# A change to a kernel

A Trainium2 kernel in Tile. Each change is traced through the code before it is run; then its result is given, and at the end why.

## The inputs

From the reference program:

~~~python
D_MODEL = 1024
BATCH = 1
SEQ = 2048
DEPTH = 1
CHUNK = 64
N_MIXERS = 2
CONV_WIDTH = 3
N_HEADS = 16
HEAD_DIM = D_MODEL // N_HEADS
LEFT_CHUNKS = 8
BAND = (LEFT_CHUNKS + 1) * CHUNK
MAX_REL_DIST = 256
N_REL = 2 * MAX_REL_DIST + 1
D_FF = (((8 * D_MODEL + 2) // 3 + 255) // 256) * 256
N_CONV_LAYERS = (DEPTH + N_MIXERS - 1) // N_MIXERS
N_ATTN_LAYERS = DEPTH // N_MIXERS
N_ADA = 6
RMS_EPS = 1e-6
NEG_INF = -1e30
kernel_name = "hybrid_conv_chunkattn_sandwich_adaln"
_drawn_inputs = setup_inputs
def setup_inputs(seed: int = 0) -> dict:
    key = jax.random.key(seed)
    ks = jax.random.split(key, 14)
    f32 = jnp.float32
    sd = D_MODEL ** -0.5
    x = jax.random.normal(ks[0], (BATCH, SEQ, D_MODEL), f32)
    c = jax.random.normal(ks[1], (BATCH, D_MODEL), f32)
    ada_w = jax.random.normal(ks[2], (DEPTH, D_MODEL, N_ADA * D_MODEL), f32) * (0.5 * sd)
    ada_b = jax.random.normal(ks[3], (DEPTH, N_ADA * D_MODEL), f32) * 0.02
    norm_gains = 1.0 + 0.02 * jax.random.normal(ks[4], (DEPTH, 4, D_MODEL), f32)
    conv_w_in = jax.random.normal(ks[5], (N_CONV_LAYERS, D_MODEL, 3 * D_MODEL), f32) * sd
    conv_w = jax.random.normal(ks[6], (N_CONV_LAYERS, CONV_WIDTH, D_MODEL), f32) * (CONV_WIDTH ** -0.5)
    conv_w_out = jax.random.normal(ks[7], (N_CONV_LAYERS, D_MODEL, D_MODEL), f32) * sd
    attn_w_qkv = jax.random.normal(ks[8], (N_ATTN_LAYERS, D_MODEL, 3 * D_MODEL), f32) * sd
    attn_rel_bias = jax.random.normal(ks[9], (N_ATTN_LAYERS, N_HEADS, N_REL), f32) * 0.1
    attn_w_out = jax.random.normal(ks[10], (N_ATTN_LAYERS, D_MODEL, D_MODEL), f32) * sd
    ffn_w_gate_up = jax.random.normal(ks[11], (DEPTH, D_MODEL, 2 * D_FF), f32) * sd
    ffn_w_down = jax.random.normal(ks[12], (DEPTH, D_FF, D_MODEL), f32) * (D_FF ** -0.5)
    return {"x": x, "c": c, "ada_w": ada_w, "ada_b": ada_b, "norm_gains": norm_gains,
            "conv_w_in": conv_w_in, "conv_w": conv_w, "conv_w_out": conv_w_out,
            "attn_w_qkv": attn_w_qkv, "attn_rel_bias": attn_rel_bias, "attn_w_out": attn_w_out,
            "ffn_w_gate_up": ffn_w_gate_up, "ffn_w_down": ffn_w_down}
def setup_inputs(seed=0):
    import zlib
    import numpy as np
    out = dict(_drawn_inputs(seed))
    spreads = {}
    factors = {'norm_gains': 3.769}
    for name, (base, spread) in spreads.items():
        noise = np.random.default_rng([zlib.crc32(name.encode()), seed]).standard_normal(out[name].shape)
        drawn = base * np.exp(spread * noise) if base else spread * noise
        out[name] = __import__('jax').numpy.asarray(drawn.astype(out[name].dtype))
    for name, factor in factors.items():
        out[name] = (out[name] * factor).astype(out[name].dtype)
    return out
~~~

## The kernel

This version passes the check below. Parts that the changes do not touch are left out, as marked.

~~~python
from contextlib import ExitStack
from functools import partial
import numpy as np
import concourse.bass as bass
import concourse.tile as tile
from concourse import mybir
from concourse._compat import with_exitstack
F32 = mybir.dt.float32
F32R = mybir.dt.float32r
AF = mybir.ActivationFunctionType
ALU = mybir.AluOpType
P = 128
D = 1024
T = 2048
FF = 2816
KD = D // P
NF = FF // P
FH = NF // 2
EPS = 1e-6
CH = 512
NU = 2
SUBS = ((0, 4), (4, 4), (8, 3))
# ... lines 23 to 31 stand in the diff
@with_exitstack
def hybrid_conv_layer(
    ctx: ExitStack,
    tc: tile.TileContext,
    x: bass.AP,
# ... lines 37 to 43 stand in the diff
    w_out: bass.AP,
    w_gu: bass.AP,
    w_down: bass.AP,
    out: bass.AP,
):
    nc = tc.nc
    class Engine:
        def __init__(self, engine):
# ... lines 52 to 57 left out
    V, A, PE, G, SP = map(Engine, (nc.vector, nc.scalar, nc.tensor, nc.gpsimd, nc.sync))
    const = ctx.enter_context(tc.tile_pool(name="const", bufs=1))
    bigs, pairs, raws, sb = (ctx.enter_context(tc.tile_pool(name=n, bufs=1)) for n in ("bigs", "pairs", "raws", "sb"))
    dram = ctx.enter_context(tc.tile_pool(name="dram", bufs=1, space=bass.MemoryType.DRAM))
    ps = ctx.enter_context(tc.tile_pool(name="ps", bufs=1, space=bass.MemoryType.PSUM))
    def big(name, dt=F32):
        return bigs.tile([P, 4, CH], dt, tag="big", bufs=NBIG, name=name)
    def raw(name):
        return raws.tile([P, CH], F32, tag="raw", bufs=NRAW, name=name)
    def pair(name):
        return pairs.tile([P, 2, CH], F32, tag="wp", bufs=NWP, name=name)
    def tmp(name):
        return sb.tile([P, CH + 2], F32, tag="tmp", bufs=NTMP, name=name)
    def small(n, name):
        return sb.tile([P, n], F32, tag="small", bufs=16, name=name)
    def bank(name):
        return ps.tile([P, CH], F32, tag="mm", bufs=8, name=name)
    now = [0]
    waiting = []
    def later(slots, f):
        waiting.append((now[0] + slots, len(waiting), f))
    def run(gen):
        def step():
            n = next(gen, None)
# ... lines 82 to 89 left out
            for w in sorted(ready, key=lambda w: w[:2]):
                waiting.remove(w)
                w[2]()
    def spare_bank():
        s = slots[min(int(now[0]), len(slots) - 1)]
        return s.ph.kind in ("in", "gu") or s.op not in ("P1", "P2")
    vt = const.tile([P, 112 + 24], F32, name="vt")[:, :112]
    A.dma_start(vt, vec)
# ... lines 98 to 104 stand in the diff
    mean = const.tile([P, 1], F32, name="mean")
    V.memset(mean, 1.0 / D)
    mhalf = const.tile([P, 4], F32, name="mhalf")
# ... lines 108 to 124 stand in the diff
            half = slice(h * CH, (h + 1) * CH)
            row = raw(f"c{ms[0]}_{h}")
            SP.dma_start(row, c_row[:, half].to_broadcast((P, CH)))
            todo = [(m, n) for m in ms for n in range(KD)]
            tiles = {}
            def load(i, half=half, todo=todo, tiles=tiles):
# ... lines 131 to 137 stand in the diff
            yield pace
            A.activation(row, row, AF.Silu)
            load(2)
            yield pace
            for i, (m, n) in enumerate(todo):
                load(i + 3)
                t = tiles.pop(i)
                V.tensor_tensor_reduce(t, t, row, 1.0, 0.0, ALU.mult, ALU.add, col(s2[m, h], n))
                yield pace
        for m in ms:
            i, which = m // 3, m % 3
            t = small(KD, f"mf{m}")
            V.tensor_tensor(t, s2[m, 0], s2[m, 1], ALU.add)
            b = vt[:, VB + m * KD : VB + (m + 1) * KD]
            if which == 0:
                V.tensor_tensor(mB[i], t, b, ALU.add)
            else:
                V.tensor_tensor(t, t, b, ALU.add)
                g = VG + (2 * i + which - 1) * KD
                if which == 1:
                    V.scalar_tensor_tensor(mA[i], t, 1.0, vt[:, g : g + KD], ALU.add, ALU.mult)
                else:
                    V.tensor_tensor(mG[i], t, vt[:, g : g + KD], ALU.mult)
            yield 1
    def root(v, name):
        q = sb.tile([P, 4], F32, tag="q", bufs=8, name=name + "q")
        G.tensor_tensor(q, v, mhalf, ALU.pow)
        yield 1
        return q
    def at_once(gen):
        while True:
            try:
                next(gen)
            except StopIteration as e:
                return e.value
    def diagonal(q, name):
        dg = tmp(name + "d")
        for t in range(4):
            V.tensor_scalar(dg[:, t * P : (t + 1) * P], ident, q[:, t : t + 1], None, ALU.mult)
        return dg
    def spread(dg, name):
        ps_ = bank(name + "b")
        PE.matmul(ps_, one, dg[:, :CH], start=True, stop=True)
        rb = sb.tile([P, CH], F32, tag="rb", bufs=NRB, name=name + "r")
        A.copy(rb, ps_)
        return rb
    def spread_later(q, name, put, lag=4):
        dg = diagonal(q, name)
        yield lag
        put(spread(dg, name))
    def keep_row(q, name):
        row = scratch([CH], name + "w")
        later(8, lambda: A.dma_start(row.rearrange("(p t) -> p t", t=4), q))
        return row
    def repeat_later(row, name, put):
        rb = sb.tile([P, CH], F32, tag="rb", bufs=NRB, name=name + "r")
        SP.dma_start(rb, row.rearrange("(a n) -> a n", a=1).to_broadcast((P, CH)))
        yield 8
        put(rb)
    def norm_of_sums(acc, name):
        st = bank(name + "s")
        for t in range(4):
            PE.matmul(st[:, t : t + 1], acc[:, t * P : (t + 1) * P], mean, start=True, stop=True)
        v = small(4, name + "v")
        V.tensor_scalar(v, st[:, :4], EPS, None, ALU.add)
        yield 1
        return (yield from root(v, name))
    def norm_of_rows(g, name, put):
        s = [small(4, f"{name}a{i}") for i in range(2)]
        rows = [(t, i) for t in range(4) for i in range(2)]
        xr = {}
        def load(k):
            if k < len(rows):
                t, i = rows[k]
                xr[k] = raw(f"xr{g}{t}{i}")
                r0 = g * CH + t * P
                SP.dma_start(xr[k], x[r0 : r0 + P, i * CH : (i + 1) * CH])
        load(0)
        yield 2
        for k, (t, i) in enumerate(rows):
            load(k + 1)
            yield 2
            A.activation(xr[k], xr[k], AF.Square, scale=1.0 / 32.0, accum_out=s[i][:, t : t + 1])
        yield 1
        v = small(4, name + "v")
        V.tensor_tensor(v, s[0], s[1], ALU.add)
        V.tensor_scalar(v, v, EPS, None, ALU.add)
        yield 1
        q = yield from root(v, name)
# ... lines 227 to 230 left out
    ops = ("A11", "A12", "A22", "S1", "S2", "S3", "S4")
    y_d = [{o: scratch([P, 4, CH], f"y{u}{o}") for o in ops} for u in range(NU)]
    act_d = [{o: scratch([P, FH, CH], f"act{u}{o}") for o in ops} for u in range(NU)]
    z_d = [[scratch([P, KD, CH], f"z{u}{c}") for c in range(2)] for u in range(NU)]
    x1_d = [[scratch([P, KD, CH], f"x1{u}{c}") for c in range(2)] for u in range(NU)]
    z2_d = [[scratch([P, KD, CH], f"z2{u}{c}") for c in range(2)] for u in range(NU)]
    weights = {"in": w_in, "out": w_out, "gu": w_gu, "down": w_down}
    kept = {}
    def width(kind, grp):
        return P * (SUBS[grp // 4][1] if kind == "down" else 4)
    def load_block(kind, grp, b):
        n = width(kind, grp)
        t = raw(f"{kind}{grp}b{b}")
        SP.dma_start(t[:, :n], weights[kind][grp, b][:, :n])
        return t[:, :n]
    class Blocks:
        NEEDS = {"P1": ("11",), "P2": ("21",), "P7": ("12", "22"), "P6": ("12", "22", "11+")}
        AFTER = {"P5": ("P2", "P6")}
        FROM = {"11": 0, "12": 1, "22": 2, "21": 3, "11+": 0}
        def __init__(self, kind, grp):
            self.kind, self.grp, self.b, self.split, self.summed = kind, grp, {}, {}, set()
        def load(self, op):
            for i in self.NEEDS.get(op, ()):
                if i not in self.b:
                    self.b[i] = load_block(self.kind, self.grp, self.FROM[i])
        def sum(self, op):
# ... lines 257 to 263 stand in the diff
                V.tensor_tensor(b["21"], b["21"], b["11+"], ALU.subtract)
                V.tensor_tensor(b["11+"], b["22"], b["11+"], ALU.subtract)
        def operand(self, op):
            return self.b[{"P1": "11", "P2": "21", "P3": "22", "P4": "21", "P5": "11+", "P6": "11+", "P7": "12"}[op]]
    class Between(Blocks):
        TURN = ("P1", "P3", "P5", "P2", "P7", "P6", "P4")
        NEEDS = {"P1": ("11",), "P3": ("22",), "P5": ("12",), "P2": ("21",)}
        AFTER = {"P5": ("P1",), "P6": ("P5",), "P4": ("P2",)}
        def sum(self, op):
            b = self.b
            if op == "P5":
                V.tensor_tensor(b["11"], b["12"], b["11"], ALU.subtract)
            elif op == "P7":
                V.tensor_tensor(b["12"], b["22"], b["12"], ALU.subtract)
            elif op == "P6":
                V.tensor_tensor(b["11"], b["22"], b["11"], ALU.subtract)
            elif op == "P4":
                V.tensor_tensor(b["21"], b["21"], b["11"], ALU.subtract)
        def operand(self, op):
            return self.b[{"P1": "11", "P3": "22", "P5": "11", "P2": "21", "P7": "12", "P6": "11", "P4": "21"}[op]]
    class Single:
        AFTER = {}
        def __init__(self, kind, grp, cols):
            self.kind, self.grp, self.cols = kind, grp, cols
        def load(self, op):
            self.t = raw(f"{self.kind}{self.grp}{op}")[:, : self.cols.stop - self.cols.start]
            if op in ("P1", "P2", "P3"):
                src = weights[self.kind][self.grp, {"P1": 0, "P2": 3, "P3": 2}[op]]
            else:
                src = kept[self.kind, self.grp, op]
            SP.dma_start(self.t, src[:, self.cols])
# ... lines 295 to 298 left out
    def sums_later(kind, grps, pace):
        for grp in grps:
            n = width(kind, grp)
            def done(op, t, grp=grp, n=n):
                kept[kind, grp, op] = scratch([P, CH], f"k{kind}{grp}{op}")
                later(3, lambda: A.dma_start(kept[kind, grp, op][:, :n], t))
            b11, b12 = (load_block(kind, grp, b) for b in (0, 1))
            yield pace
            b22 = load_block(kind, grp, 2)
            yield pace
            G.tensor_tensor(b11, b12, b11, ALU.subtract)
            done("P5", b11)
            b21 = load_block(kind, grp, 3)
            yield pace
            G.tensor_tensor(b12, b22, b12, ALU.subtract)
            done("P7", b12)
            yield pace
            G.tensor_tensor(b22, b22, b11, ALU.subtract)
            done("P6", b22)
            yield pace
            G.tensor_tensor(b21, b21, b22, ALU.subtract)
            done("P4", b21)
            yield pace
    class Weight:
        def __init__(self, kind, grp, op, of, keep=False, ks=None, whole_words=False):
            self.whole_words = whole_words
            self.kind, self.grp, self.op, self.of, self.keep = kind, grp, op, of, keep
            self.key = (kind, grp, op)
            self.n = width(kind, grp)
            if ks:
                self.n = len(ks) * P
                self.of = Single(kind, grp, slice(ks[0] * P, (ks[-1] + 1) * P))
            elif of:
                of.split[op] = self
        def whole(self):
            if self.of is None:
                self.w = pair(f"{self.kind}{self.grp}{self.op}k")
                SP.dma_start(self.w[:, :, : self.n], kept[self.key][:, :, : self.n])
        def blocks(self):
            if self.of:
                self.of.load(self.op)
        def sums(self):
            if self.of:
                for op in self.of.AFTER.get(self.op, ()):
                    advance("low", self.of.split[op].place)
                self.of.sum(self.op)
        def high(self):
            if self.of:
                self.t = self.of.operand(self.op)
                if self.whole_words:
                    return
                self.w = pair(f"{self.kind}{self.grp}{self.op}")
                A.copy(self.w[:, 0, : self.n].bitcast(F32R), self.t)
# ... lines 352 to 358 stand in the diff
                    later(lag, lambda: E.dma_start(kept[self.key][:, :, :n], w[:, :, :n]))
    class Phase:
        def __init__(self, kind, u):
            self.kind, self.u, self.name = kind, u, f"{kind}{u}"
            self.A = {}
            if kind == "in":
                turn = ((0,), (1,), (2,), (3,)) if u == 0 else ((1,), (0, 2), (3,))
# ... lines 366 to 371 left out
    class Slot:
        def __init__(self, ph, n, op, sub=0):
            self.ph, self.n, self.op, self.sub = ph, n, op, sub
            self.g = ph.state[n]
            self.key, self.ks, subs = 0, range(4), 1
            if ph.kind == "down":
                self.key, self.ks, subs = sub, range(SUBS[sub][1]), len(SUBS)
            elif ph.kind == "out" and op in ("P1", "P2"):
                self.ks, subs = (range(3), range(3, 4))[sub], 2
            self.first, self.last = sub == 0, sub == subs - 1
            if ph.kind == "in":
                self.grp = 3 * self.g.i + "cCb".index(self.g.what)
            else:
                self.grp = sub * 4 + n if ph.kind == "down" else n
# ... lines 386 to 408 left out
    class Group:
        def __init__(self, ph, n, what, i):
            self.ph, self.n, self.what, self.i = ph, n, what, i
            self.name = f"{ph.name}{what}{i}"
            self.done = set()
        def dst(self, c):
# ... lines 415 to 419 left out
            if c == "22" and self.ph.name == "in0":
                return raw(f"{self.name}_{c}")
            t = tmp(f"{self.name}_{c}")
            setattr(self, "t" + c, t)
            return t[:, 2:]
        def act(self, tok):
            k, pos = self.i % FH, 2 * (self.i // FH)
            if k not in self.ph.y:
                self.ph.y[k] = big(f"{self.ph.name}a{k}")
            return self.ph.y[k][:, pos + tok, :]
        def after(self, op):
            if op == "P1":
                self.c11 = self.dst("11")
                A.copy(self.c11, self.pa)
            elif op == "P2":
                V.tensor_tensor(self.c11, self.pb, self.c11, ALU.add)
                self.ready("11")
            elif op == "P6":
                self.c21 = self.dst("21")
                A.copy(self.c21, self.pa)
            elif op == "P5":
                self.c22 = self.dst("22")
                A.copy(self.c22, self.pa)
# ... lines 443 to 454 left out
        def ready_c(self, c, lower=0):
# ... lines 456 to 543 left out
    def add_square(acc, key, z, name, E=G, lag=1, in_turn=True):
# ... lines 545 to 549 left out
        if key not in acc:
            acc[key] = tmp(name)
            square(acc[key])
        else:
            sq = tmp(name)
# ... lines 555 to 560 left out
    def sums(t, d, k, name, own=None):
        s1, s2, s4 = (tmp(f"{name}{i}")[:, :CH] for i in (1, 2, 4))
# ... lines 563 to 585 left out
    def high(t, kn, name):
        hi = big(name + "h", F32R)
        A.copy(hi[:, :kn, :], t[:, :kn, :])
        return hi
    def low(t, hi, kn, name=None):
        lo = big(name + "l", F32R) if name else t.bitcast(F32R)
# ... lines 592 to 597 left out
    class Features:
# ... lines 599 to 601 left out
        def load(self, *keys):
            for key in keys:
                self.t[key] = big(f"{self.ph.name}{key}")
                self.src(self.t[key], *self.place[key])
        def scale(self, key, k4s=range(4)):
            tok, kk = self.place[key]
            for k4 in k4s:
                scaled(self.t[key], self.i, kk, self.rb[tok], k4)
        def shift(self, key, k4s=range(4)):
            for k4 in k4s:
                shifted(self.t[key], self.i, self.place[key][1], k4)
        def s1(self):
            V.tensor_tensor(self.t["c"], self.t["c"], self.t["d"], ALU.add)
        def s4(self):
            V.tensor_tensor(self.t["b"], self.t["b"], self.t["a"], ALU.subtract)
        SOURCE = {"A11": "a", "A12": "b", "S3": "e", "S2": "a", "S1": "c", "S4": "b", "A22": "d"}
        def high(self, op):
            self.hi[op] = high(self.t[self.SOURCE[op]], 4, self.ph.name + op)
        def low(self, op):
            self.ph.A[op, 0] = low(self.t[self.SOURCE[op]], self.hi[op], 4, self.ph.name + op)
        def upper(self, op, shift=False, less=None):
            t, name = self.t[self.SOURCE[op]], self.ph.name + op
            A_ = self.ph.A[op, 0] = big(name + "h", F32R), big(name + "l", F32R)
            for k4 in range(4):
                if shift:
                    self.shift(self.SOURCE[op], (k4,))
                if less:
                    a, b = (self.t[x] for x in less)
                    V.tensor_tensor(t[:, k4, :], a[:, k4, :], b[:, k4, :], ALU.subtract)
                A.copy(A_[0][:, k4, :], t[:, k4, :])
# ... lines 632 to 634 left out
        def lower(self, op, k4s):
            t, (hi, lo) = self.t[self.SOURCE[op]], self.ph.A[op, 0]
            for k4 in k4s:
                V.tensor_tensor(lo[:, k4, :], t[:, k4, :], hi[:, k4, :].bitcast(F32), ALU.subtract)
# ... lines 639 to 657 left out
    def loaded(ph, slots, first):
        d = (y_d if ph.kind == "out" else act_d)[ph.u]
        tiles = {}
        for n, s in enumerate(slots):
            if s.n == 0:
# ... lines 663 to 668 left out
                def load(op=op, k0=k0, k=k, t=tiles[op, s.key], name=name):
                    if not t:
                        t[0] = big(name)
                    SP.dma_start(t[0][:, k, :], d[op][:, k0 + k.start : k0 + k.stop, :])
                def upper(k=k, t=tiles[op, s.key], name=name):
                    if len(t) < 2:
                        t[1] = big(name + "h", F32R)
                    A.copy(t[1][:, k, :], t[0][:, k, :])
                def lower(op=op, key=s.key, k=k, t=tiles[op, s.key]):
                    lo = t[0].bitcast(F32R)
                    V.tensor_tensor(lo[:, k, :], t[0][:, k, :], t[1][:, k, :].bitcast(F32), ALU.subtract)
                    ph.A[op, key] = t[1], lo
                if ph.kind == "out" and op in ("A11", "A12", "S1", "S2"):
                    if s.sub == 0:
# ... lines 683 to 688 left out
                        def lower_of(src, last=last):
                            hi, lo = last()
# ... lines 691 to 704 left out
    slots, first, own = [], {}, {}
    for ph in phases:
        ph.last = ph is phases[-1]
        own[ph.name] = s = resident(ph) if ph.kind in ("in", "gu") else lockstep(ph)
        ph.y, ph.parts, ph.acc, ph.tiles_done = {}, {}, {}, [0, 0]
# ... lines 710 to 718 left out
    order, of = [], {}
# ... lines 720 to 727 left out
        ph = s.ph
        if ph.kind in ("out", "down"):
# ... lines 730 to 747 left out
        w.place = i
    steps = {"whole": [0, WHOLE], "blocks": [0, BLOCKS], "low": [0, LOW], "high": [0, HIGH], "sums": [0, SUMS]}
    BEFORE = {"low": "high", "high": "sums", "sums": "blocks"}
    def advance(step, to):
        st = steps[step]
        while st[0] <= to:
            if step in BEFORE:
                advance(BEFORE[step], st[0])
            getattr(order[st[0]], step)()
            st[0] += 1
    def supply(i):
        for step, (_, ahead) in steps.items():
# ... lines 760 to 763 left out
    def after_out(ph, tok):
        u = ph.u
        rb = {}
        yield 7
        q = yield from norm_of_sums(ph.acc[tok], f"n{u}{tok}")
        row = keep_row(q, f"n{u}{tok}")
# ... lines 770 to 772 left out
        tiles = {}
        def load(k):
            z, xt = raw(f"zz{u}{tok}{k}"), raw(f"xx{u}{tok}{k}")
            SP.dma_start(z, z_d[u][tok][:, k, :])
            SP.dma_start(xt, xt_d[u * 2 + tok, k // 4][:, (k % 4) * CH : (k % 4 + 1) * CH])
            tiles[k] = z, xt
# ... lines 779 to 794 left out
    def after_down(ph, tok):
        u = ph.u
        rb = {}
# ... lines 798 to 805 left out
        else:
            row = keep_row(q, f"o{u}{tok}")
            yield 18 + 10 * tok
            yield from repeat_later(row, f"o{u}{tok}", partial(put, rb, 0))
        tiles = {}
        def load(k):
            xt = raw(f"xo{u}{tok}{k}")
            SP.dma_start(xt, x1_d[u][tok][:, k, :])
            if ph.last:
                z = ph.z(tok, k)
            else:
                z = raw(f"zo{u}{tok}{k}")
                SP.dma_start(z, z2_d[u][tok][:, k, :])
            tiles[k] = z, xt
        load(0)
        yield 1
        load(1)
        yield 2
        for k in range(KD):
            if k + 2 < KD:
                load(k + 2)
            z, xt = tiles.pop(k)
            V.scalar_tensor_tensor(z, z, col(mG[1], k), rb[0], ALU.mult, ALU.mult)
            V.tensor_tensor(xt, xt, z, ALU.add)
# ... lines 830 to 834 left out
    def sums_of_squares(ph, sq, first):
        for t in range(4):
            PE.matmul(col(ph.st, t + 4 * first), sq[:, t * P : (t + 1) * P], mean, start=True, stop=True)
    def all_but_one(ph):
        ph.st = bank("lasts")
        sums_of_squares(ph, ph.acc[1], True)
    def last_half(ph):
        u, tok = ph.u, 1
        sums = {}
        def add_x(k):
            sums[k] = bank(f"lastx{k}")
            PE.matmul(sums[k], ident, ph.xt[k], start=True, stop=False, skip_group_check=True)
        v = small(4, "lastv")
        V.tensor_scalar(v, ph.st[:, 4:8], EPS, None, ALU.add)
        for k in ON_PE[:2]:
            add_x(k)
        sums_of_squares(ph, ph.sq, False)
        for k in ON_PE[2:]:
            add_x(k)
        V.tensor_tensor(v, v, ph.st[:, :4], ALU.add)
        q = at_once(root(v, "last"))
        dg = tmp("lastd")
        b, warm = bank("lastb"), bank("lastw")
        for t in range(4):
            c = slice(t * P, (t + 1) * P)
            V.tensor_scalar(dg[:, c], ident, q[:, t : t + 1], None, ALU.mult)
            PE.matmul(b[:, c], one, dg[:, c], start=True, stop=True)
        for _ in range(2):
            PE.matmul(warm, one, dg[:, :CH], start=True, stop=True)
        for k in LAST_TURN:
            z, xt = ph.z(tok, k), ph.xt[k]
            V.tensor_tensor(z, z, b, ALU.mult)
            if k in ON_PE:
                PE.matmul(sums[k], ident, z, start=False, stop=True, skip_group_check=True)
                A.copy(xt, sums[k])
                A.dma_start(out_tile(u, tok, k), xt)
            else:
                (G if k in ON_POOL else V).tensor_tensor(xt, xt, z, ALU.add)
                SP.dma_start(out_tile(u, tok, k), xt)
        yield
    def before_last(ph):
        ph.xt = {}
        for k in range(KD):
            ph.xt[k] = raw(f"xl{k}")
            SP.dma_start(ph.xt[k], x1_d[ph.u][1][:, k, :])
    for ph in phases:
        if ph.kind not in ("out", "down"):
            continue
        ph.zt = {}
        def z(tok, n, ph=ph):
            if (tok, n // 4) not in ph.zt:
                ph.zt[tok, n // 4] = big(f"{ph.name}z{tok}{n // 4}")
            return ph.zt[tok, n // 4][:, n % 4, :]
        def tile_ready(tok, n, zt, ph=ph):
            if not ph.last:
                d = (z_d if ph.kind == "out" else z2_d)[ph.u][tok]
                later(1, partial(SP.dma_start, d[:, n, :], zt))
        def half_ready(tok, ph=ph):
            run((after_out if ph.kind == "out" else after_down)(ph, tok))
        ph.z, ph.tile_ready, ph.half_ready = z, tile_ready, half_ready
    def from_xt(u):
# ... lines 896 to 919 stand in the diff
                sq[tok] = small(4, f"a{tok}")
# ... lines 921 to 964 stand in the diff
                    multiply(slots[first + n], (k,), follow=False)
        def follow(first, ns=range(3)):
            for n in ns:
                slots[first + n].g.after(slots[first + n].op)
        def passed(i):
# ... lines 970 to 1128 stand in the diff
                lower("S2", k - 1)
        lower("S2", 3)
# ... lines 1131 to 1143 stand in the diff
        f = first[ph.name]
        if ph.kind in ("out", "down"):
            loaded(ph, own[ph.name], f)
            continue
        turn = {}
        for i, s in enumerate(slots):
            if s.ph is ph and s.n == 0 and s.op not in turn:
                turn[s.op] = i
        def at(op, off, fn, turn=turn):
# ... lines 1153 to 1159 left out
        else:
            rb = {}
            src = lambda t, tok, kk, u=ph.u: SP.dma_start(t, x1_d[u][tok][:, kk * 4 : kk * 4 + 4, :])
            for tok, op in ((0, "P1"), (1, "P7")):
                go = lambda u=ph.u, tok=tok, rb=rb: run(repeat_later(rb1[u, tok], f"h{u}{tok}", partial(put, rb, tok)))
                at(op, -18 - 2 * ph.u, go)
            normalized(Features(ph, src, rb, 1), at, 2 * ph.u)
# ... lines 1167 to 1173 left out
    def multiply(s, ks=None, follow=True):
        g, op = s.g, s.op
        ks = ks or s.ks
        if s.first and op in ("P1", "P2", "P7") and ks[0] == 0:
            t = bank(f"{s.ph.name}{op}_{s.n}")
# ... lines 1179 to 1181 left out
        if s.w.whole_words:
            for k in ks:
                PE.matmul(acc, s.w.t[:, k * P : (k + 1) * P], s.ph.whole[op][:, k, :], start=False,
                          stop=k == s.ks[-1], skip_group_check=True)
            if follow:
                g.after(op)
            return
        hi, lo = s.ph.A[FEATURES[op], s.key]
        begin = s.first and op in ("P1", "P2", "P7")
        last = s.last and ks[-1] == s.ks[-1]
        for k in ks:
            c = slice((k - s.ks[0]) * P, (k - s.ks[0] + 1) * P)
            wh, wl = s.w.w[:, 0, c].bitcast(F32R), s.w.w[:, 1, c].bitcast(F32R)
            PE.matmul(acc, wh, hi[:, k, :], start=begin and k == 0, stop=False, skip_group_check=True)
            PE.matmul(acc, wl, hi[:, k, :], start=False, stop=False, skip_group_check=True)
            PE.matmul(acc, wh, lo[:, k, :], start=False, stop=last and k == ks[-1], skip_group_check=True)
        if last and follow:
# ... lines 1199 to 1214 left out
def kernel(x, c, ada_w, ada_b, norm_gains, conv_w_in, conv_w, conv_w_out,
# ... lines 1216 to 1218 left out
    cont = np.ascontiguousarray
    asn = np.asarray
    def blocks(w, pairs, subs):
        w = asn(w)
        half = w.shape[0] // 2
        r = np.zeros((len(subs) * len(pairs), 4, P, CH), np.float32)
        for s, (k0, kn) in enumerate(subs):
            for n, (c1, c2) in enumerate(pairs):
                for b, (h, c) in enumerate(((0, c1), (0, c2), (1, c2), (1, c1))):
                    t = w[h * half + k0 * P : h * half + (k0 + kn) * P, c * P : (c + 1) * P]
                    r[s * len(pairs) + n, b, :, : kn * P] = t.reshape(kn, P, P).transpose(1, 0, 2).reshape(P, kn * P)
        return r
    aw = asn(ada_w)[0]
    in_pairs = [p for j in range(4) for p in ((8 + j, 16 + j), (12 + j, 20 + j), (j, 4 + j))]
    gu_pairs = [(f + FH * i, NF + f + FH * i) for f in range(FH) for i in range(2)]
    arrays = {
        "x_d": cont(asn(x)[0]),
        "xt_d": cont(asn(x)[0].reshape(T // CH, CH, 2, 4, P).transpose(0, 2, 4, 3, 1)).reshape(T // CH, 2, P, 4 * CH),
        "vec_d": cont(np.concatenate([
# ... lines 1238 to 1245 stand in the diff
        "w_gu_d": blocks(asn(ffn_w_gate_up)[0], gu_pairs, SUBS[:1]),
        "w_down_d": blocks(asn(ffn_w_down)[0], [(i, i + 4) for i in range(4)], SUBS),
    }
    nc = bacc.Bacc("TRN2", target_bir_lowering=False, num_devices=1, dynamic_dma_scratch_size=256)
    args = [nc.dram_tensor(n, a.shape, F32, kind="ExternalInput").ap() for n, a in arrays.items()]
    args.append(nc.dram_tensor("out_d", (T // CH, 2, P, 4 * CH), F32, kind="ExternalOutput").ap())
    with tile.TileContext(nc) as tc:
        hybrid_conv_layer(tc, *args)
    r = run_bass_kernel_spmd(nc, [arrays], core_ids=[0])
    o = r.results[0]["out_d"].reshape(T // CH, 2, P, 4, CH).transpose(0, 4, 1, 3, 2)
    return cont(o).reshape(1, T, D)
~~~

## The check

Each version is built for the chip and then run in the instruction-level simulator with its race detector on. The run must end, and the outputs must be finite and agree with the reference within bounds. A version can fail by a data race, a semaphore race, a deadlock, NaN or inf, wrong values, a read of memory that it has not written, or a refusal by the build. The simulator fills memory that was never written with NaN and refuses most reads of bytes that still belong to an earlier tile. Tile gives a tile its slot at its first write; tiles of one tag take their slots in the order in which the code first writes them, while other ready work may be reordered; a deadlock over slots is found when the kernel is built.

## Change 1, to the kernel above

~~~diff
--- before.py
+++ after.py
@@ -23,9 +23,11 @@
 LEAD = 3
 UNSPLIT = {"P5": "c"}
 EARLY = 5
+LOW_ON_POOL = ()
+T3_ON_POOL = ()
 WHOLE, BLOCKS, SUMS, HIGH, LOW = 5, 9, 7, 5, 4
 NBIG, NWP, NRAW, NTMP, NRB = 17, 7, 16, 10, 2
-VB, VG, VW, VC = 0, 48, 80, 104
+VB, VG, VW = 0, 48, 80
 FEATURES = {"P1": "A11", "P2": "A12", "P3": "S4", "P4": "A22", "P5": "S1", "P6": "S2", "P7": "S3"}
 LEAD_TURN = ("P1", "P2", "P7", "P6", "P5", "P3", "P4")
 STEP_TURN = ("P1", "P2", "P6", "P5", "P3", "P7", "P4")
@@ -37,7 +39,6 @@
     xt_d: bass.AP,
     vec: bass.AP,
     eye: bass.AP,
-    ada1: bass.AP,
     ada: bass.AP,
     c_row: bass.AP,
     w_in: bass.AP,
@@ -98,7 +99,7 @@
     ident = const.tile([P, P], F32, name="ident")
     c_half = [tmp(f"c1_{h}")[:, :CH] for h in range(2)]
     for h in range(2):
-        A.dma_start(c_half[h], c_row[:, h * CH : (h + 1) * CH].to_broadcast((P, CH)))
+        A.dma_start(c_half[h][0:1, :], c_row[:, h * CH : (h + 1) * CH])
     A.dma_start(ident, eye)
     one = const.tile([P, P], F32, name="one")
     V.memset(one, 1.0)
@@ -108,17 +109,11 @@
     V.memset(mhalf, -0.5)
     carry = const.tile([P, KD, 2], F32, name="carry")
     V.memset(carry, 0.0)
-    cact = const.tile([P, KD], F32, name="cact")
-    A.activation(cact, vt[:, VC : VC + KD], AF.Silu)
     mA = [const.tile([P, KD], F32, name=f"mA{i}") for i in range(2)]
     mB = [const.tile([P, KD], F32, name=f"mB{i}") for i in range(2)]
     mG = [const.tile([P, KD], F32, name=f"mG{i}") for i in range(2)]
     def col(t, k):
         return t[:, k : k + 1]
-    def columns(row, r, n=4):
-        A.copy(r[0:1, : n * P], row[0:1, : n * P])
-        for c in range(n):
-            PE.transpose(row[:, c : c + 1], r[0:1, c * P : (c + 1) * P], ident[0:1, 0:1])
     def mods_later(ms, pace):
         s2 = {(m, h): sb.tile([P, KD], F32, tag="ms", bufs=4, name=f"ms{m}_{h}") for m in ms for h in range(2)}
         for h in range(2):
@@ -131,7 +126,7 @@
                 if i < len(todo):
                     m, n = todo[i]
                     tiles[i] = raw(f"ada{m}_{half.start}_{n}")
-                    SP.dma_start(tiles[i], ada[m - 1, n][:, half])
+                    SP.dma_start(tiles[i], ada[m, n][:, half])
             load(0)
             yield pace
             load(1)
@@ -257,7 +252,7 @@
             b = self.b
             if op in ("P7", "P6") and "T3" not in self.summed:
                 self.summed.add("T3")
-                V.tensor_tensor(b["12"], b["22"], b["12"], ALU.subtract)
+                (G if self.kind == "in" and self.grp in T3_ON_POOL else V).tensor_tensor(b["12"], b["22"], b["12"], ALU.subtract)
             if op == "P6":
                 V.tensor_tensor(b["11+"], b["12"], b["11+"], ALU.add)
             if op == "P5":
@@ -352,7 +347,7 @@
         def low(self):
             if self.of and not self.whole_words:
                 w, n = self.w, self.n
-                V.tensor_tensor(w[:, 1, :n].bitcast(F32R), self.t, w[:, 0, :n], ALU.subtract)
+                (G if self.place in LOW_ON_POOL else V).tensor_tensor(w[:, 1, :n].bitcast(F32R), self.t, w[:, 0, :n], ALU.subtract)
                 if self.keep:
                     kept[self.key] = scratch([P, 2, CH], f"k{self.kind}{self.grp}{self.op}")
                     E, lag = (SP, 1) if self.kind == "gu" else (A, 2)
@@ -896,24 +891,26 @@
         return lambda t, tok, kk: SP.dma_start(t, xt_d[u * 2 + tok, kk].rearrange("p (a b) -> p a b", a=4))
     def start():
         ph = phases[0]
-        rb, mods, rows, xr = {}, {}, {}, {}
+        rb, mods, xr = {}, {}, {}
         f = Features(ph, from_xt(0), rb, 0)
-        s2 = [sb.tile([P, KD], F32, tag="ms", bufs=4, name=f"ms1_{h}") for h in range(2)]
+        s2 = {(m, h): sb.tile([P, KD], F32, tag="ms", bufs=4, name=f"ms{m}_{h}") for m in (0, 1) for h in range(2)}
         two = lambda ap: ap.rearrange("p (a b) -> p a b", a=2)
         pair_of = lambda t, i: t[:, 2 * i : 2 * i + 2, :]
+        mBS = const.tile([P, KD // 2], F32, name="mBS")
         def load_rows(tok):
             xr[tok] = [big(f"xr{tok}_{i}") for i in range(2)]
             for r in range(4):
                 r0 = tok * CH + r * P
                 SP.dma_start(pair_of(xr[tok][r // 2], r % 2), two(x[r0 : r0 + P, :]))
-        def load_scale(q):
-            t = mods[1, q] = big(f"ada1_{q}")
+        def load_mods(m, q):
+            t = mods[m, q] = big(f"ada{m}_{q}")
             for i in range(2):
-                SP.dma_start(pair_of(t, i), two(ada[0, 2 * q + i]))
-        def load_shift(q):
-            t = mods[0, q] = big(f"ada0_{q}")
-            for i in range(2):
-                SP.dma_start(pair_of(t, i), two(ada1[2 * q + i]))
+                SP.dma_start(pair_of(t, i), two(ada[m, 2 * q + i]))
+        def load_half(key, i):
+            tok, kk = f.place[key]
+            if key not in f.t:
+                f.t[key] = big(f"{ph.name}{key}")
+            SP.dma_start(pair_of(f.t[key], i), two(xt_d[tok * 1, kk][:, 2 * i * CH : 2 * (i + 1) * CH]))
         sq = {}
         def squares(tok, rs):
             if tok not in sq:
@@ -921,44 +918,59 @@
             for r in rs:
                 t = pair_of(xr[tok][r // 2], r % 2)
                 A.activation(t, t, AF.Square, scale=1.0 / 32.0, accum_out=col(sq[tok], r))
-        def factor(tok, meanwhile=lambda: None):
+        def factor(tok):
             v = small(4, f"v{tok}")
             V.tensor_scalar(v, sq[tok], EPS, None, ALU.add)
             steps = root(v, f"r{tok}")
             next(steps)
-            meanwhile()
-            return diagonal(at_once(steps), f"r{tok}")
-        def shifts(q):
-            t = mods[0, q].rearrange("p a b -> p (a b)").rearrange("p (k n) -> p k n", k=KD)
-            rows[q] = bank(f"pms{q}")
-            for k in range(KD):
-                PE.matmul(rows[q][0:1, :256], col(cact, k), t[:, k, :], start=k == 0, stop=k == KD - 1)
-        def turned(q):
-            columns(rows[q], mods[0, q][:, 0, :], 2)
-        def scales(q, i):
+            return steps
+        def dots(m, q, i):
             for h in range(2):
-                t = mods[1, q][:, 2 * i + h, :]
-                V.tensor_tensor_reduce(t, t, c_half[h], 1.0, 0.0, ALU.mult, ALU.add, col(s2[h], 2 * q + i))
-        def fold(q):
+                t = mods[m, q][:, 2 * i + h, :]
+                V.tensor_tensor_reduce(t, t, c_half[h], 1.0, 0.0, ALU.mult, ALU.add, col(s2[m, h], 2 * q + i))
+        whole_dots = set()
+        def dots_mult(m, q, i):
+            for h in range(2):
+                t = mods[m, q][:, 2 * i + h, :]
+                G.tensor_tensor(t, t, c_half[h], ALU.mult)
+        def dots_sum(m, q, i):
+            t = pair_of(mods[m, q], i)
+            A.activation(t, t, AF.Copy, accum_out=col(s2[m, 0], 2 * q + i))
+            whole_dots.add((m, q))
+        def fold(m, q):
             n = slice(2 * q, 2 * q + 2)
-            t = small(2, f"mf{q}")
-            V.tensor_tensor(t, s2[0][:, n], s2[1][:, n], ALU.add)
-            V.tensor_tensor(t, t, vt[:, VB + KD + n.start : VB + KD + n.stop], ALU.add)
-            V.scalar_tensor_tensor(mA[0][:, n], t, 1.0, vt[:, VG + n.start : VG + n.stop], ALU.add, ALU.mult)
-            V.tensor_tensor(mB[0][:, n], rows[q][:, :2], vt[:, VB + n.start : VB + n.stop], ALU.add)
-        def mult(key, k4):
-            t = f.t[key][:, k4, :]
-            V.tensor_tensor(t, t, rb[f.place[key][0]], ALU.mult)
-        def shift(key, k4):
-            t, k = f.t[key][:, k4, :], f.place[key][1] * 4 + k4
-            A.activation(t, t, AF.Identity, bias=col(mB[0], k), scale=col(mA[0], k))
-        def upper(op, k4):
+            t = small(2, f"mf{m}{q}")
+            if (m, q) in whole_dots:
+                t = s2[m, 0][:, n]
+            else:
+                V.tensor_tensor(t, s2[m, 0][:, n], s2[m, 1][:, n], ALU.add)
+            b = vt[:, VB + m * KD + n.start : VB + m * KD + n.stop]
+            if m == 0:
+                V.tensor_tensor(mB[0][:, n], t, b, ALU.add)
+            else:
+                t2 = small(2, f"mg{q}")
+                V.tensor_tensor(t2, t, b, ALU.add)
+                V.scalar_tensor_tensor(mA[0][:, n], t2, 1.0, vt[:, VG + n.start : VG + n.stop], ALU.add, ALU.mult)
+        def mult(key, ks):
+            f.scale(key, ks)
+        shift_of = lambda key, k: col(mB[0], f.place[key][1] * 4 + k)
+        def planes(op):
             if (op, 0) not in ph.A:
                 ph.A[op, 0] = big(f"{ph.name}{op}h", F32R), big(f"{ph.name}{op}l", F32R)
-            A.copy(ph.A[op, 0][0][:, k4, :], f.t[f.SOURCE[op]][:, k4, :])
-        def lower(op, k4):
-            hi, lo = ph.A[op, 0]
-            V.tensor_tensor(lo[:, k4, :], f.t[f.SOURCE[op]][:, k4, :], hi[:, k4, :].bitcast(F32), ALU.subtract)
+            return ph.A[op, 0]
+        def upper(op, k):
+            key = f.SOURCE[op]
+            if op in ("A11", "A12", "A22"):
+                A.activation(planes(op)[0][:, k, :], f.t[key][:, k, :], AF.Identity, bias=shift_of(key, k))
+            else:
+                A.copy(planes(op)[0][:, k, :], f.t[key][:, k, :])
+        def lower(op, k, E=V):
+            key = f.SOURCE[op]
+            hi, lo = planes(op)
+            if op in ("A11", "A12", "A22"):
+                V.scalar_tensor_tensor(lo[:, k, :], f.t[key][:, k, :], shift_of(key, k), hi[:, k, :].bitcast(F32), ALU.add, ALU.subtract)
+            else:
+                E.tensor_tensor(lo[:, k, :], f.t[key][:, k, :], hi[:, k, :].bitcast(F32), ALU.subtract)
         def products(first, ks, ns=range(3)):
             for k in ks:
                 for n in ns:
@@ -970,159 +982,154 @@
             now[0] = i
             due()
         load_rows(0)
-        load_scale(0)
-        load_shift(0)
-        f.load("a")
+        load_mods(1, 0)
+        load_mods(0, 0)
+        load_half("a", 0)
+        advance("blocks", 1)
+        load_half("a", 1)
         advance("blocks", 2)
-        load_scale(1)
-        load_shift(1)
+        load_mods(1, 1)
+        load_mods(0, 1)
         advance("blocks", 4)
         f.load("b")
-        load_scale(2)
-        load_shift(2)
+        load_mods(1, 2)
+        load_mods(0, 2)
         advance("blocks", 7)
-        load_shift(3)
+        load_mods(1, 3)
+        load_mods(0, 3)
         load_rows(1)
-        load_scale(3)
         advance("blocks", 9)
         f.load("c")
         advance("blocks", 12)
         f.load("d")
         advance("blocks", 15)
-        def split(key, op, ks):
-            for k in ks:
-                shift(key, k)
-                upper(op, k)
-                lower(op, k)
         w = tmp("w")[:, :CH]
         V.memset(w, 1.0)
         b = bank("wb")
         def warm(n):
             for _ in range(n):
                 PE.matmul(b, one, w, start=True, stop=True)
+        warm(2)
+        cb = [bank(f"cb{h}") for h in range(2)]
+        for h in range(2):
+            PE.matmul(cb[h], one[0:1, :], c_half[h][0:1, :], start=True, stop=True)
         warm(8)
-        squares(0, range(4))
+        squares(0, (0, 1))
         for h in range(2):
-            A.activation(c_half[h], c_half[h], AF.Silu)
-        dg = factor(0)
+            A.activation(c_half[h], cb[h], AF.Silu)
+        squares(0, (2, 3))
+        steps = factor(0)
+        dots(1, 0, 0)
+        dg = diagonal(at_once(steps), "r0")
         rb[0] = spread(dg, "r0")
-        scales(0, 0)
-        scales(0, 1)
-        shifts(0)
+        warm(4)
+        dots(1, 0, 1)
+        fold(1, 0)
+        dots(0, 0, 0)
+        dots(0, 0, 1)
+        fold(0, 0)
         advance("high", 0)
-        for k in range(3):
-            mult("a", k)
-        turned(0)
-        warm(2)
-        fold(0)
-        mult("a", 3)
+        mult("a", (0,))
+        upper("A11", 0)
         advance("low", 0)
-        for k in range(2):
-            shift("a", k)
+        mult("a", (1,))
+        lower("A11", 0)
+        upper("A11", 1)
+        advance("high", 1)
+        lower("A11", 1)
+        advance("high", 2)
+        advance("low", 2)
+        products(0, range(2))
+        for i in range(2):
+            dots_mult(0, 1, i)
+        dots(1, 1, 0)
+        dots(1, 1, 1)
+        fold(1, 1)
+        advance("high", 4)
+        advance("low", 4)
+        products(3, range(2), range(2))
+        dots_sum(0, 1, 0)
+        dots_sum(0, 1, 1)
+        mult("a", (2, 3))
+        fold(0, 1)
+        for k in (2, 3):
             upper("A11", k)
             lower("A11", k)
-            advance("high", 1 + k)
-            advance("low", 1 + k)
-        products(0, range(2))
-        scales(1, 0)
-        scales(1, 1)
-        shifts(1)
-        advance("high", 4)
-        advance("low", 4)
-        products(3, range(2), range(1))
-        turned(1)
-        fold(1)
-        products(4, range(2), range(1))
-        split("a", "A11", range(2, 4))
-        products(0, range(2, 4))
-        for k in range(4):
-            mult("b", k)
-        shifts(2)
-        scales(2, 0)
-        scales(2, 1)
-        products(3, range(2, 4), range(1))
+        products(0, range(2, 4), range(5))
+        for i in range(2):
+            dots_mult(0, 2, i)
+        dots(1, 2, 0)
+        dots(1, 2, 1)
+        fold(1, 2)
+        mult("b", (0, 1))
+        advance("high", 7)
+        dots_sum(0, 2, 0)
+        dots_sum(0, 2, 1)
+        fold(0, 2)
+        for k in (0, 1):
+            upper("A12", k)
+            lower("A12", k)
+        follow(0, range(3))
+        follow(3, range(2))
+        advance("low", 6)
+        products(5, range(2), range(2))
+        for i in range(2):
+            dots_mult(0, 3, i)
         squares(1, range(2))
-        turned(2)
-        advance("high", 7)
-        products(4, range(2, 4), range(1))
         advance("low", 7)
+        dots(1, 3, 0)
+        dots(1, 3, 1)
+        fold(1, 3)
+        mult("b", (2, 3))
+        advance("high", 9)
+        advance("low", 9)
+        dots_sum(0, 3, 0)
+        dots_sum(0, 3, 1)
+        fold(0, 3)
+        for k in (2, 3):
+            upper("A12", k)
+            lower("A12", k)
         squares(1, range(2, 4))
-        fold(2)
-        shifts(3)
-        v = small(4, "v1")
-        V.tensor_scalar(v, sq[1], EPS, None, ALU.add)
-        steps = root(v, "r1")
-        next(steps)
-        shift("b", 0)
-        upper("A12", 0)
-        scales(3, 0)
-        lower("A12", 0)
-        shift("b", 1)
-        upper("A12", 1)
-        scales(3, 1)
-        dg = at_once(steps)
-        lower("A12", 1)
-        turned(3)
-        fold(3)
-        dg = diagonal(dg, "r1")
-        products(5, range(2), range(1))
+        products(5, range(2, 4), range(2))
+        follow(5, range(2))
+        products(7, range(4), range(1))
+        steps = factor(1)
+        dg = diagonal(at_once(steps), "r1")
         rb[1] = spread(dg, "r1")
-        products(6, range(2), range(1))
-        advance("sums", 12)
-        shift("b", 2)
-        upper("A12", 2)
-        mult("c", 0)
-        lower("A12", 2)
-        mult("c", 1)
-        shift("b", 3)
-        upper("A12", 3)
-        lower("A12", 3)
-        follow(0, range(3))
-        mult("c", 2)
-        mult("c", 3)
-        products(5, range(2, 4), range(2))
-        follow(3, range(2))
-        advance("high", 9)
-        follow(5, range(1))
-        advance("low", 8)
-        follow(6, range(1))
-        products(7, range(4), range(1))
-        for k in range(4):
-            shift("c", k)
-        advance("low", 9)
+        V.tensor_tensor(mBS, mB[0][:, :4], mB[0][:, 4:], ALU.add)
         products(8, range(4), range(1))
         follow(7, range(1))
         products(9, range(4), range(1))
+        follow(8, range(2))
+        advance("sums", 10)
         f.t["e"] = big(f"{ph.name}e")
         def e(k):
+            mult("c", (k,))
             V.tensor_tensor(f.t["e"][:, k, :], f.t["a"][:, k, :], f.t["c"][:, k, :], ALU.subtract)
             upper("S3", k)
+        advance("high", 10)
         e(0)
-        advance("high", 10)
+        advance("low", 10)
         e(1)
-        follow(8, range(1))
-        advance("low", 10)
         lower("S3", 0)
+        advance("sums", 12)
         advance("high", 11)
-        advance("low", 11)
-        follow(9, range(1))
         lower("S3", 1)
         e(2)
+        advance("low", 11)
         advance("high", 12)
         e(3)
+        lower("S3", 2)
         advance("low", 12)
-        lower("S3", 2)
         lower("S3", 3)
         products(10, range(2))
         products(10, range(2, 4))
         passed(10)
-        for k in range(4):
-            mult("d", k)
-            shift("d", k)
         advance("sums", 15)
         advance("high", 15)
         for k in range(4):
-            V.tensor_tensor(f.t["a"][:, k, :], f.t["d"][:, k, :], f.t["e"][:, k, :], ALU.subtract)
+            mult("d", (k,))
+            V.scalar_tensor_tensor(f.t["a"][:, k, :], f.t["d"][:, k, :], shift_of("d", k), f.t["e"][:, k, :], ALU.add, ALU.subtract)
             upper("S2", k)
             if k:
                 advance("low", 12 + k)
@@ -1131,13 +1138,17 @@
         follow(10)
         ph.whole = {op: f.t[key] for op, key in UNSPLIT.items()}
         for k in range(4):
-            V.tensor_tensor(f.t["c"][:, k, :], f.t["c"][:, k, :], f.t["d"][:, k, :], ALU.add)
+            V.scalar_tensor_tensor(f.t["c"][:, k, :], f.t["c"][:, k, :], col(mBS, k), f.t["d"][:, k, :], ALU.add, ALU.add)
             if k:
                 advance("sums", 15 + k)
         advance("high", 18)
-        f.s4()
+        def s4():
+            for k in range(4):
+                V.scalar_tensor_tensor(f.t["b"][:, k, :], f.t["b"][:, k, :], shift_of("b", k), f.t["a"][:, k, :], ALU.add, ALU.subtract)
+        s4()
         for i, step in ((15, partial(f.high, "S4")), (16, partial(f.low, "S4")),
-                        (17, partial(f.high, "A22")), (18, partial(f.low, "A22")),
+                        (17, lambda: [upper("A22", k) for k in range(4)]),
+                        (18, lambda: [lower("A22", k) for k in range(4)]),
                         (22, partial(f.high, "S1")), (23, partial(f.low, "S1"))):
             schedule(i, step)
     for ph in phases[1:]:
@@ -1238,8 +1249,7 @@
             asn(ada_b)[0].reshape(48, P), asn(norm_gains)[0].reshape(32, P),
             asn(conv_w)[0].reshape(24, P), asn(c)[0].reshape(8, P)]).T),
         "eye_d": np.eye(P, dtype=np.float32),
-        "ada1_d": cont(aw[:, :D].reshape(2, 4, P, 4, 256).transpose(3, 0, 2, 1, 4)).reshape(8, P, D),
-        "ada_d": cont(aw[:, D:].T.reshape(5, KD, P, D)),
+        "ada_d": cont(aw.T.reshape(6, KD, P, D)),
         "c_row_d": cont(asn(c)[0].reshape(1, D)),
         "w_in_d": blocks(asn(conv_w_in)[0], in_pairs, SUBS[:1]),
         "w_out_d": blocks(asn(conv_w_out)[0], [(i, i + 4) for i in range(4)], SUBS[:1]),
~~~

### Trace

1. The diff, in order.
 - Constants: empty `LOW_ON_POOL` and `T3_ON_POOL`; `VC` goes.
 - Signature: `ada1` goes.
 - `c_half`: the DMA fills only partition 0 of two `tmp` tiles.
 - `cact` and `columns` go.
 - `mods_later` indexes `ada[m, n]`.
 - `Blocks.sum` and `Weight.low` gain an engine choice.
 - `start()`: both modulations use dot products (`ms` tiles, `big` tiles `ada{m}_{q}`), shifts are folded into `upper`/`lower`/S1/S2/S4, `mBS` is new, banks `cb0` and `cb1` are new, and the schedule is rewritten.
 - Host: one `ada_d` of `(6, KD, P, D)`.

2. Arguments. The dict order is x, xt, vec, eye, ada, c_row, w_in, and the signature has the same order. `vec` keeps its 112 rows (48+32+24+8), so `vt` stays full although its last 8 columns are unused. `aw.T` is [6144, 1024]; reshaped, `ada[m, n]` is [128, 1024] for modulation m, block n. The old array started at modulation 1 and was read with `m - 1`, so the new `m` reads the same rows.

3. Engine choices. `self.place in ()` and `self.grp in ()` are false, so V keeps the work. This closes.

4. `c_half`: who fills partitions 1 to 127? `PE.matmul(cb[h], one[0:1, :], c_half[h][0:1, :], ...)` has K=1, M=128, N=512 fp32, one full bank, and reads only the DMA-written row. It copies c into all 128 partitions. `A.activation(c_half[h], cb[h], AF.Silu)` then writes all 512 columns before `dots(1, 0, 0)`. `one` and `w` are memset earlier. ScalarE may read PSUM. This closes.

5. Do the eight banks suffice? First writes run: wb, cb0, cb1, r0b, then P1 for slots 0, 1, 2, 3; slot 4 is the ninth. By then wb's last `warm(4)` is past, Silu has read cb0 and cb1, and r0b has been copied. Slots 0 to 4 must be P1, since the old code completed slots 3 and 4 on A11 alone. Slots 5 and 6 bring live banks to 7; `follow(5, range(2))` comes before slot 7, so 6 are live after it, then r1b and slot 8 make at most 8. `follow(7, range(1))` precedes slot 9. Each `follow` of P2 needs `c11`, and `follow(0, range(3))` and `follow(3, range(2))` were written earlier. No bank wait depends on later work.

6. `big`, 17 slots. Loads: xr0 (2), ada1_0, ada0_0, a, ada1_1, ada0_1, b, ada1_2, ada0_2, ada1_3, ada0_3, xr1 (2), c, d make 16. The 17th is A11h; the 18th, A11l, needs a release, and xr0 was last read by `squares(0, (2, 3))`. A12's two planes take xr0_1 and ada1_0 or ada0_0, whose dots precede. `e` and S3's planes come after every mods and rows tile is read. This closes.

7. `pair`, 7 slots. `advance("high", 4)` holds 5. `advance("high", 7)` writes an eighth, and `products(0, range(2, 4), range(5))` already ended the use of slots 0 to 2. `high 9` needs two more of those. `high 10`, `high 11` and `high 12` take the places of slots 5, 6 and 7, all finished. `high 15` needs three of the places of slots 3, 4 and 8 to 12, whose last reads are written earlier.

8. Are weights ready at each product? products(0) follows low 2; products(3) low 4; products(5) with two slots low 6; products(7) low 9; products(10) low 12. All hold.

9. `raw`: the block loads still advance to 2, 4, 7, 9, 12, 15, with c and d between the same steps on SP. Early blocks are released by high and low on A and V, which need only loads placed earlier. `tmp`, 10 slots: c1_0, c1_1, w, r0d, five c11, r1d, 10 even with nothing released. `small` tiles `mf0_1` to `mf0_3` are never written on the whole-dots path and so take no slot. `ms`: four tiles, four slots, all read by `fold` before later modulations write.

10. Is unwritten `s2` read? `dots_sum` writes only `s2[0, 0]` for q=1, 2, 3; `fold` then takes `t = s2[m, 0][:, n]` and leaves `s2[0, 1]` alone. For (0, 0), `dots` writes both halves. `dots_sum(0, 1, 0)` writes column 2 from the sum over 2×512 products, the full row. The multiply is on GPSIMD, SBUF only, and legal. `A.activation(..., AF.Copy, accum_out=...)` has the form of the Square sums.

11. Are mA and mB columns written before use? `mult("a", (0,))` and `(1,)` use columns 0 and 1 from fold(1, 0); `mult("a", (2, 3))` follows fold(1, 1); `upper` at k=2, 3 follows fold(0, 1). b's columns 4 and 5 follow folds of q=2, columns 6 and 7 those of q=3. `mBS` follows fold(0, 3).

12. Does `f.scale` apply mA? The body of `scaled` is left out; it receives `self.i`, `kk` and `k4`, which a column of mA[i] would need beside rb, and the separate `shifted` takes no rb. The printed call fits t·mA·rb.

13. Shift algebra. From S1=c+d, e=a−c, S2=d−e, S4=b−S2, the tiles are a (token 0, half 0), b (0, 1), c (1, 0), d (1, 1). In e, a and c carry the same unadded shift, which cancels. S2 = (d + shift_d) − e is right. S1 = (c + mBS) + d, with `mBS` = mB[:4] + mB[4:], holds both shifts. S4 = (b + shift_b) − a, with a now S2, is right. A11, A12 and A22 add the shift in `upper`, and `lower` computes (t + shift) − hi. d stays unshifted until slots 17 and 18, where A22 adds it, so nothing is added twice. mult("c") comes before e(k), mult("d") before S2.

14. Generators. `factor` runs `next(steps)` past `root`'s only yield; `at_once(steps)` returns q by StopIteration. rb has two slots: r0 and r1. This closes.

15. `load_half("a", i)`: `xt_d[0, 0][:, 1024i : 1024(i+1)]` viewed as [P, 2, 512] goes to planes 2i and 2i+1. `mBS` adds 16 bytes per partition of data where `cact`'s 32 go.

16. No fault was found. The riskiest new access is the use of unshifted tiles in S1 to S4, closed by the `mBS` and `shift_of` additions with the cancellation in `e`; next comes the partly written `s2[0, 1]`, closed by the `whole_dots` branch. What remains open is the unprinted `scaled`. The forecast is a pass.

Verdict before the run: it passes the check (chance of passing: 88 in 100).

### Result

The version passed the check.

## Why change 1 passed

A near version deadlocked:

~~~text
DeadlockException: Deadlock detected!
Tile in3b0_730 (needed by I-731, InstDMACopy from kernel.py::57) is waiting for a slot of tag 'raw' of pool 'raws' (bufs=16); all of that tag's slots are held by in0b0_219, in0b1_205, in0b2_207, in0b3_181, in1b0_221, in1b1_209, in1b2_211, in1b3_183, in2b0_223, in2b1_213, in2b2_215, in2b3_185, in3b1_726, in3b2_728, in3b3_199, in4b3_201.
Tile in0P2_3_486 (needed by I-487, InstMatmult from kernel.py::57) is waiting for a slot of tag 'mm' of pool 'ps' (bufs=8); all of that tag's slots are held by in0P1_0_299, in0P1_1_303, in0P1_2_307, in0P1_3_341, in0P1_4_345, in0P2_0_432, in0P2_1_436, in0P2_2_440.
[cut]
~~~

From that version to this one:

~~~diff
--- before.py
+++ after.py
@@ -1071,10 +1071,11 @@
             lower("A12", k)
         follow(0, range(3))
-        products(5, range(2), range(3))
+        follow(3, range(2))
+        advance("low", 6)
+        products(5, range(2), range(2))
         for i in range(2):
             dots_mult(0, 3, i)
         squares(1, range(2))
         advance("low", 7)
-        follow(3, range(2))
         dots(1, 3, 0)
         dots(1, 3, 1)
@@ -1083,5 +1084,4 @@
         advance("high", 9)
         advance("low", 9)
-        products(8, range(2), range(2))
         dots_sum(0, 3, 0)
         dots_sum(0, 3, 1)
@@ -1091,9 +1091,15 @@
             lower("A12", k)
         squares(1, range(2, 4))
-        products(5, range(2, 4), range(5))
+        products(5, range(2, 4), range(2))
+        follow(5, range(2))
+        products(7, range(4), range(1))
         steps = factor(1)
         dg = diagonal(at_once(steps), "r1")
         rb[1] = spread(dg, "r1")
         V.tensor_tensor(mBS, mB[0][:, :4], mB[0][:, 4:], ALU.add)
+        products(8, range(4), range(1))
+        follow(7, range(1))
+        products(9, range(4), range(1))
+        follow(8, range(2))
         advance("sums", 10)
         f.t["e"] = big(f"{ph.name}e")
@@ -1119,5 +1125,4 @@
         products(10, range(2))
         products(10, range(2, 4))
-        follow(5, range(5))
         passed(10)
         advance("sums", 15)
~~~

The tightest place is tag `mm`, with 8 banks. P1 banks for groups 0 to 4 stay live after `follow(0, range(3))` and `follow(3, range(2))`: `multiply` begins a bank only for P1, P2 and P7, and `after("P6")` reads `self.pa` again. That leaves three banks. `products(5, range(2), range(2))` makes 7 live. `follow(5, range(2))` reads both P2 banks, so slot 7 makes 6, the bank of `spread(dg, "r1")` 7 and slot 8 at most 8. `follow(7, range(1))` stands before slot 9.

The near version opened three P2 banks with `products(5, range(2), range(3))`, reaching 8. It then wrote `products(8, range(2), range(2))`, while the only P2 follow, `follow(5, range(5))`, stood after `products(10, range(2, 4))`. The message shows this: `in0P2_3_486` waits while five `in0P1` and three `in0P2` tiles hold all 8 slots. The `raw` wait of `in3b0_730` is likely a consequence, since block tiles are freed by work queued behind; the message is cut before any proof.

The deciding rules come from the stated check, the message and the `Engine` wrapper's `keep_in_program_order`: tiles of one tag get slots in written order, each engine here keeps its written order, and a slot cycle is found at build.

The trace in hindsight. The forecast was right. Step 5 decided it: its counts of 7, 6 and at most 8 live banks recount correctly, and it places the P2 follows before slots 7 and 9. It leaves unsaid why the P1 banks stay live. Step 14 says "runs `next(steps)` past `root`'s only yield"; `next` stops at that `yield 1`, and `at_once` resumes it, so its finding stands. Step 12 rested on the left-out body of `scaled`. Step 9's "10 even with nothing released" for `tmp` rested on left-out lines, because `ready("11")` runs in `follow(5, range(2))` before r1d and its allocations are not printed. The pass settles, for this check, that `scaled` fits and that the `tmp` slots suffice; the chip is not run.

To carry over. When products of a group are moved ahead of their follow-ups in a kernel that keeps each engine's written order, count the PSUM banks live at each first write, keeping those that later products accumulate into, and check that a freeing read is written before the ninth.
